# A change to a kernel

A Trainium2 kernel in Tile. Each change is traced through the code before it is run; then its result is given, and at the end why.

## The inputs

From the reference program:

~~~python
D_MODEL = 1024
BATCH = 1
SEQ = 512
DEPTH = 2
CHUNK = 64
SGU_GROUPS = 4
SGU_GROUP_DIM = 64
SGU_WIDTH = SGU_GROUPS * SGU_GROUP_DIM
SGU_BLOCK = 128
RET_HEADS = 4
RET_KDIM = 64
RET_VDIM = 64
POOL_WINDOWS = (2, 4, 8, 16)
POOL_GROUP_DIM = 64
POOL_WIDTH = 4 * POOL_GROUP_DIM
MLA_HEADS = 4
MLA_Q_RANK = 256
MLA_KV_RANK = 128
MLA_NOPE_DIM = 64
MLA_ROPE_DIM = 32
MLA_V_DIM = 64
Q_BLOCK = 128
ROPE_BASE = 10000.0
N_BRANCH = 4
BRANCH_WIDTH = 256
D_FF = 2816
PLE_DIM = 256
ALPHA = (2 * DEPTH) ** 0.25
BETA = (8 * DEPTH) ** -0.25
LN_EPS = 1e-5
RMS_EPS = 1e-6
GN_EPS = 1e-5
IN_SIZES = (SGU_WIDTH, SGU_WIDTH,
            RET_HEADS * RET_KDIM, RET_HEADS * RET_KDIM, RET_HEADS * RET_VDIM, RET_HEADS * RET_VDIM,
            POOL_WIDTH,
            MLA_Q_RANK, MLA_KV_RANK, MLA_ROPE_DIM,
            N_BRANCH * D_MODEL)
IN_COLS = sum(IN_SIZES)
kernel_name = 'hybrid_gated_streaming_block'
~~~

The reference program's inputs, by name, type and shape:

~~~text
x: float32 [1, 512, 1024]
p: float32 [2, 1, 512, 256]
positions: int32 [1, 512]
ffn1_up: float32 [2, 1024, 5632]
ffn1_down: float32 [2, 2816, 1024]
ln1_g: float32 [2, 1024]
ln1_b: float32 [2, 1024]
w_in: float32 [2, 1024, 6304]
sgu_ln_g: float32 [2, 256]
sgu_ln_b: float32 [2, 256]
sgu_w: float32 [2, 4, 128, 128]
sgu_b: float32 [2, 4, 128]
pool_w: float32 [2, 4, 64, 64]
pool_scale: float32 [2, 256]
mla_q_norm: float32 [2, 256]
mla_kv_norm: float32 [2, 128]
mla_w_uq: float32 [2, 256, 384]
mla_w_ukv: float32 [2, 128, 512]
w_branch: float32 [2, 4, 256, 1024]
w_out: float32 [2, 1024, 1024]
ln2_g: float32 [2, 1024]
ln2_b: float32 [2, 1024]
ffn2_up: float32 [2, 1024, 5632]
ffn2_down: float32 [2, 2816, 1024]
w_ple_gate: float32 [2, 1024, 1024]
w_ple: float32 [2, 256, 1024]
ln3_g: float32 [2, 1024]
ln3_b: float32 [2, 1024]
~~~

## The kernel

This version passes the check below. Parts that the changes do not touch are left out, as marked.

~~~python
import math
from contextlib import ExitStack
import numpy as np
import concourse.bass as bass
import concourse.tile as tile
from concourse import mybir
F32 = mybir.dt.float32
F32R = mybir.dt.float32r
I32 = mybir.dt.int32
AF = mybir.ActivationFunctionType
ALU = mybir.AluOpType
AX = mybir.AxisListType
PSUM = bass.MemoryType.PSUM
DRAM = bass.MemoryType.DRAM
P = 128
D = 1024
KD = D // P
SEQ = 512
NT = SEQ // P
DEPTH = 2
NFF = 22
ALPHA2 = 2.0 * float(np.float32((2 * DEPTH) ** 0.25))
CHUNKS = ((0, 6), (6, 12), (12, 18), (18, 22))
HT = SEQ // 2
HK = KD // 2
T2 = 7
# ... lines 27 to 31 left out
        self.gen, self.ready, self.done = gen, 0.0, False
class Weave:
# ... lines 34 to 41 left out
    def step(self, c):
        self.depth += 1
        try:
            wait = next(c.gen)
            c.ready = self.now + wait
# ... lines 47 to 50 left out
    def spawn(self, gen):
        c = Chain(gen)
        self.chains.append(c)
        self.step(c)
        return c
    def need(self, *cs):
        for c in cs:
            while not c.done:
                self.now = max(self.now, c.ready)
                self.step(c)
class Trunk:
    def __init__(self, tc, ctx, t):
# ... lines 63 to 65 left out
        self.ring = pool(name="ring", bufs=1)
        self.small = pool(name="small", bufs=4)
        self.dram = pool(name="dram", bufs=1, space=DRAM)
        self.psum = pool(name="psum", bufs=8, space=PSUM)
        c = self.const
        self.qh, self.ql = [c.tile([P, 7, HK, HT], F32R, tag=q, name=q) for q in ("qh", "ql")]
        self.z = [c.tile([P, D], F32, tag=f"z{i}", name=f"z{i}") for i in range(NT)]
# ... lines 73 to 79 stand in the diff
        return self.psum.tile(shape or [P, 512], F32, tag="b", name=name)
    def slot(self):
        self.nslot += 1
        p, n = (self.more, 2) if self.more and self.nslot % 7 > 4 else (self.ring, 5)
        return [p.tile([P, 1024], F32R, tag=q, name=q, bufs=n) for q in ("whi", "wlo")]
    def stage(self):
        self.nstage += 1
        p, n = (self.more, 3) if self.more and self.nstage % 8 > 4 else (self.ring, 5)
        return p.tile([P, 1024], F32, tag="stage", name="stage", bufs=n)
    def halves(self, src, n):
        h, lo = self.slot()
        self.split(h[:, :n], lo[:, :n], src[:, :n])
        return h, lo
    def weights(self, src, n=1024):
        s = self.stage()
        self.nc.sync.dma_start(out=s[:, :n], in_=src)
        return self.halves(s, n)
    def mm3(self, ps, lh, ll, rh, rl, start, stop, **more):
        mm = self.nc.tensor.matmul
        mm(ps, lh, rl, start=start, stop=False, **more)
        mm(ps, ll, rh, start=False, stop=False, **more)
        mm(ps, lh, rh, start=False, stop=stop, **more)
        self.w.tick(3 * max(ps.free_size() / 2370.0, 0.105))
    def mm(self, ps, l, r, start, stop):
        self.nc.tensor.matmul(ps, l, r, start=start, stop=stop)
# ... lines 105 to 108 left out
    def split(self, hi, lo, src):
        self.nc.scalar.copy(hi, src)
        self.nc.vector.tensor_tensor(lo, src, hi.bitcast(F32), op=ALU.subtract)
# ... lines 112 to 115 left out
    def open_more(self):
        self.extra = ExitStack()
        return self.extra.enter_context(self.tc.tile_pool(name="more", bufs=1, reuse_waits="tile"))
# ... lines 119 to 124 left out
    def begin(self, up, fp):
        v = self.nc.vector
        ws = [self.slot() for _ in range(4)]
        raw = [self.stage() for q in range(4)]
        ps = [self.bank("up") for _ in range(4)]
        warm = fp.tile([P, 2, SEQ], F32, tag="cc", name="warm", bufs=3)
        self.nc.vector.memset(warm, 0.0)
        warm = warm[:, 0].bitcast(F32R)
        for _ in range(12):
            self.nc.tensor.matmul(ps[3], warm[:, :P], warm, start=True, stop=True)
        xs = [fp.tile([P, HK, SEQ], F32, tag="h", name=f"x0_{q}", bufs=3) for q in range(2)]
        def part(w, q, k):
            c = 512 * (q // 2) + P * (k % HK)
            return w[2 * (q % 2) + k // HK][:, c:c + P]
        for kk in range(KD // 2):
            x = xs[kk // 2][:, 2 * (kk % 2):2 * (kk % 2) + 2, :]
            def weight(q):
                c = 512 * (q // 2) + 256 * (kk % 2)
                n, c = 2 * (q % 2) + kk // 2, slice(c, c + 256)
                self.nc.sync.dma_start(out=raw[n][:, c], in_=up[0][:, n, c])
                self.split(ws[n][0][:, c], ws[n][1][:, c], raw[n][:, c])
            weight(0)
            for j in range(2):
                k = 2 * kk + j
                self.nc.sync.dma_start(out=x[:, j, :], in_=self.t["xT"][:, k, :])
                sl = (slice(None), slice(0, 4, 3) if k < HK else slice(1, 3), k % HK, slice(None))
                self.split(self.qh[sl], self.ql[sl], x[:, j, :].rearrange("p (c n) -> p c n", c=2))
            for q in range(1, 4):
                weight(q)
        for kk in range(KD // 2):
# ... lines 155 to 164 stand in the diff
            v.tensor_tensor(t[0], b[0][0], b[0][1], op=ALU.subtract)
            self.combine(t, b[0][1], b[1][0], b[1][1])
            for c in range(4):
# ... lines 168 to 176 stand in the diff
        v = self.nc.vector
        v.tensor_tensor(t[2], b22, b12, op=ALU.subtract)
        v.scalar_tensor_tensor(t[1], t[0], -1.0, b22, op0=ALU.mult, op1=ALU.subtract)
        v.scalar_tensor_tensor(t[3], t[1], -1.0, b21, op0=ALU.mult, op1=ALU.subtract)
    def blocks(self, src, n):
        add = lambda o, x, y: self.nc.vector.tensor_tensor(o[:, :n], x[:, :n], y[:, :n], op=ALU.add)
        def get(q):
            s = self.stage()
            self.load(s[:, :n], src[:, q, :])
            return s
        early = (yield) or self.more is None
        a11 = get(0)
        yield self.halves(a11, n)
        a12 = get(1)
        yield self.halves(a12, n)
        if early:
            a11 = get(0)
# ... lines 194 to 206 left out
    def unit(self, src, n, tok, c11, c12, c22, early=False):
        nc = self.nc
        v = nc.vector
        sides, wide = (2, n // 4) if tok else (n // 512, HT)
        bank = lambda q: self.bank(q, [P, sides * wide])
        both = lambda ps: ps.rearrange("p (j n) -> p j n", j=sides)
        ws = self.blocks(src, n)
        next(ws)
        where = {"B11": 0, "B21": 1, "B22": 2, "T1": 3, "T2": 4, "T3": 5, "T4": 6}
        def product(ps, b, first, w):
            q = where[b]
            for j in range(sides):
                if tok and q < 2:
                    self.ready(j)
                for k in range(HK):
                    if tok:
                        s, c = slice(j * P, (j + 1) * P), slice(k * wide, (k + 1) * wide)
                        ops = self.qh[:, q, k, s], self.ql[:, q, k, s], w[0][:, c], w[1][:, c]
                    else:
                        c = slice(j * 512 + k * P, j * 512 + (k + 1) * P)
                        ops = w[0][:, c], w[1][:, c], self.qh[:, q, k, :], self.ql[:, q, k, :]
                    self.mm3(ps[:, j * wide:(j + 1) * wide], *ops, first and j == 0 and k == 0, k == HK - 1,
                             skip_group_check=True)
        X, Z = bank("sX"), bank("sZ")
        self.ready(*(range(NT // 2) if not tok else ()))
        product(X, "B11", True, ws.send(early))
        nc.scalar.copy(c11, both(X))
        product(Z, "B21", True, next(ws))
        v.tensor_tensor(c11, both(Z), c11, op=ALU.add)
        yield
        self.ready(*range(NT))
        Y = bank("sY")
        product(X, "T2", False, next(ws))
        nc.scalar.copy(c12, both(X))
        product(Y, "T1", True, next(ws))
        nc.scalar.copy(c22, both(Y))
        product(X, "T3", False, next(ws))
        v.scalar_tensor_tensor(c22, both(X), -1.0, c22, op0=ALU.mult, op1=ALU.subtract)
        product(Y, "B22", False, next(ws))
        v.tensor_tensor(c12, both(Y), c12, op=ALU.add)
        product(X, "T4", False, next(ws))
        yield both(X)
    def tok_unit(self, src, n, raw, early=False):
        w = n // 4
        u = self.unit(src, n, True, raw[:, 0:2, :w], raw[:, 2:4, :w], raw[:, 2:4, w:], early)
        next(u)
        yield
        self.nc.scalar.activation(raw[:, 0:2, w:], next(u), AF.Copy, scale=-1.0)
        yield
# ... lines 256 to 259 left out
    def trig(self, scratch):
# ... lines 261 to 273 left out
        A, B, C = two_pi * 2048, two_pi, 65536.0
        a1, a2, a3 = parts(A, 2, 12)
        b1, b2, b3 = parts(B, 2, 12)
        c1, c2, c3, c4 = parts(C - two_pi * round(C / two_pi), 3, 8)
# ... lines 278 to 331 left out
    def affine(self, gb, i):
        z, pin = self.z[i], self.tc.keep_in_program_order
        pin(self.nc.vector.tensor_tensor(z, z, gb[:, 0, :], op=ALU.mult))
        pin(self.nc.vector.tensor_tensor(z, z, gb[:, 1, :], op=ALU.add))
    def gains(self, l, which):
        gb = self.small.tile([P, 2, KD], F32, tag="gbT", name="gbT", bufs=2)
# ... lines 338 to 343 left out
    def norm_last(self, z, i, g, b):
# ... lines 345 to 349 left out
        for c in cols:
            nc.vector.scalar_tensor_tensor(z[:, c], z[:, c], mv[:, 0:1], g[:, c], op0=ALU.subtract, op1=ALU.mult)
# ... lines 352 to 354 left out
    def norm(self, z, i, gb, keep):
# ... lines 356 to 359 left out
        r = self.rstd(mv[:, 1:2], 4e-5, 1, "ln")
        nc.vector.scalar_tensor_tensor(nm, mv[:, 0:1], -1.0, r, op0=ALU.mult, op1=ALU.mult)
        for c in (slice(0, 512), slice(512, D)):
            nc.scalar.activation(z[:, c], z[:, c], AF.Identity, scale=r[:, 0:1], bias=nm[:, 0:1])
        if keep:
            self.aside(self.scratch[i], z)
        s = slice((i % 2) * P, (i % 2 + 1) * P)
        part = lambda x, q: x[:, q, :, s]
# ... lines 368 to 374 stand in the diff
                k = 4 * j + q
                self.transpose(ps[:, q, :], z[:, k * P:(k + 1) * P])
            for q in range(4):
# ... lines 378 to 402 stand in the diff
    def ffn(self, l, which, last):
        pool = lambda n: self.tc.tile_pool(name=f"{n}{l}{which}", bufs=1, reuse_waits="tile")
        if which == 2:
            with pool("ple") as pp:
                self.ple(l, self.z, pp)
        with pool("ffn") as fp:
            self.ffn_body(l, which, last, fp, self.z)
    def ffn_body(self, l, which, last, fp, z):
# ... lines 411 to 417 stand in the diff
        def finish(pr, cc, X, nb):
            nc.scalar.activation(cc, cc, AF.Silu)
            h[pr] = fp.tile([P, 2, 2, SEQ], F32R, tag="h", name="hp", bufs=3)
            v.scalar_tensor_tensor(side(cc[:, 0]), X, -1.0, side(cc[:, 0]), op0=ALU.mult, op1=ALU.mult)
            v.tensor_tensor(cc[:, 1], cc[:, 1], nb, op=ALU.mult)
            halves = lambda x: x.rearrange("p j (c n) -> p c j n", c=2)
            self.split(halves(h[pr][:, 0]), halves(h[pr][:, 1]), cc.rearrange("p c (j n) -> p c j n", j=2))
        def down(k0, k1, first):
            prs = range(k0 // 2, k1 // 2)
            for half in range(2):
                ps = [self.bank(f"dn{i}") for i in range(NT)]
                for pr in prs:
                    w = self.weights(dn[pr, half])
                    for i in range(NT):
                        for j in range(2):
                            s, m = slice(i * P, (i + 1) * P), slice(j * 512, (j + 1) * 512)
                            self.mm3(ps[i], h[pr][:, 0, j, s], h[pr][:, 1, j, s], w[0][:, m], w[1][:, m],
                                     2 * pr + j == k0, 2 * pr + j == k1 - 1)
                for i in range(NT):
                    zs = z[i][:, half * 512:(half + 1) * 512]
# ... lines 438 to 441 left out
        def down_last(k0, k1, gb):
            prs = range(k0 // 2, k1 // 2)
            self.nslot = 4
            ws = {(pr, half): self.weights(dn[pr, half]) for half in range(2) for pr in prs}
            self.ln = []
            for i in range(NT):
# ... lines 448 to 451 left out
                for half, pr in order:
# ... lines 453 to 455 left out
                    for j in range(2):
                        s, m = slice(i * P, (i + 1) * P), slice(j * 512, (j + 1) * 512)
                        self.mm3(ps[half], h[pr][:, 0, j, s], h[pr][:, 1, j, s], w[0][:, m], w[1][:, m],
                                 2 * pr + j == k0, 2 * pr + j == k1 - 1)
                    if pr == prs[-1]:
                        zs = z[i][:, half * 512:(half + 1) * 512]
                        v.tensor_tensor(zs, zs, ps[half], op=ALU.add)
                        self.stats(z[i], i, half)
                if last:
                    self.norm_last(z[i], i, gb[:, 0, :], gb[:, 1, :])
                else:
                    self.ln.append(self.w.spawn(self.norm(z[i], i, gb, which == 1)))
        def rows(at=l):
            gb = fp.tile([P, 2, D], F32, tag="h", name="gb", bufs=3)
            self.load_gb(gb, at, 3)
            return gb
        if which == 1 and l:
            gb = rows(l - 1)
        for ci, (k0, k1) in enumerate(CHUNKS):
            first, tail = ci == 0, ci == len(CHUNKS) - 1
# ... lines 476 to 500 stand in the diff
                down_last(k0, k1, gb)
            else:
                down(k0, k1, first)
    def lead(self, ps, h, fp):
        h[0] = fp.tile([P, 2, 2, SEQ], F32R, tag="h", name="hp", bufs=3)
        cc = fp.tile([P, 2, SEQ], F32, tag="cc", name="cc", bufs=3)
        for q in range(2):
            self.nc.scalar.activation(cc[:, q], ps[2 * q], AF.Silu)
            self.nc.vector.tensor_tensor(cc[:, q], cc[:, q], ps[2 * q + 1], op=ALU.mult)
# ... lines 510 to 520 stand in the diff
            for i in range(NT):
                s = slice(i * P, (i + 1) * P)
                pw = self.bank("pw")
                for k in range(2):
# ... lines 525 to 544 stand in the diff
        tt = pool.tile([P, 2, nh, half], F32, tag="t2", name="rt", bufs=T2)
        t1, t2 = tt[:, 0], tt[:, 1]
        x1, x2, o1, o2 = x[:, :, :half], x[:, :, half:], o[:, :, :half], o[:, :, half:]
        v = self.nc.vector
        v.tensor_tensor(t1, x2, s, op=ALU.mult)
        v.tensor_tensor(t2, x1, s, op=ALU.mult)
        v.tensor_tensor(o1, x1, c, op=ALU.mult)
        v.tensor_tensor(o2, x2, c, op=ALU.mult)
        v.tensor_tensor(o1, o1, t1, op=ALU.subtract)
        v.tensor_tensor(o2, o2, t2, op=ALU.add)
    def to_feature(self, y, src, i):
        ps = self.bank("yT", [P, 2, P])
        for k in range(2):
            self.transpose(ps[:, k, :], src[:, k * P:(k + 1) * P])
        sl = (slice(None), slice(0, 2), slice(i * P, (i + 1) * P))
        self.split(y[0][sl], y[1][sl], ps)
    def mix(self, l):
        nc, t, tc = self.nc, self.t, self.tc
        spawn, need = self.w.spawn, self.w.need
        with ExitStack() as outer:
# ... lines 565 to 569 left out
            def branch(b, y, first=False, final=None):
                v = nc.vector
                for q in range(2):
                    wb = self.weights(t["wbr"][l, b, q])
                    G = op.tile([P, 4, SEQ], F32, tag="gate", name="gate")
                    a, c = slice(0, HT), slice(HT, SEQ)
                    u = self.unit(t["wg"][l, b, q], 1024, False, G[:, 0:2, a], G[:, 0:2, c], G[:, 2:4, c])
                    next(u)
                    nc.scalar.activation(G[:, 2:4, a], next(u), AF.Tanh, scale=-0.5)
                    nc.scalar.activation(G[:, 0:2, :], G[:, 0:2, :], AF.Tanh, scale=0.5)
                    nc.scalar.activation(G[:, 2:4, c], G[:, 2:4, c], AF.Tanh, scale=0.5)
                    for j in range(4):
                        f = 4 * q + j
                        ps = self.bank("br")
                        for k in range(2):
                            m = slice((2 * j + k) * P, (2 * j + k + 1) * P)
                            self.mm3(ps, wb[0][:, m], wb[1][:, m], y[0][:, k, :], y[1][:, k, :], k == 0, k == 1)
                        out = accs[f] if first else G[:, j, :]
                        v.scalar_tensor_tensor(out, G[:, j, :], 1.0, ps, op0=ALU.add, op1=ALU.mult)
                        if not first:
                            v.tensor_tensor(accs[f], accs[f], G[:, j, :], op=ALU.add)
# ... lines 591 to 618 stand in the diff
                    raw[q] = cp.tile([P, NT, 512], F32, tag="big8", name=q, bufs=3)
                    for u in self.tok_unit(t["w" + q][l], 1024, raw[q]):
                        pass
                need(c3[0])
                need(*c3[1])
                y1 = pair(1)
                c1 = self.retention(l, cp, y1, raw["qk"], raw["vg"])
                branch(3, y3)
                need(c1[0])
                need(*c1[1])
            z = self.z
            with tc.tile_pool(name=f"tail{l}", bufs=1, side="right", reuse_waits="tile") as mp:
                mg = mp.tile([P, 2, KD, SEQ], F32R, tag="mg", name="mg")
                gb = mp.tile([P, 2, D], F32, tag="gb", name="gb")
                self.load_gb(gb, l, 1)
# ... lines 634 to 637 left out
                more = self.open_more()
                for half in range(2):
# ... lines 640 to 645 left out
                    def add(i):
                        zs = z[i][:, half * 512:(half + 1) * 512]
                        nc.vector.scalar_tensor_tensor(zs, zs, ALPHA2, ps[i], op0=ALU.mult, op1=ALU.add)
                        self.stats(z[i], i, half)
                    late = range(4 - LATE, 4) if half else []
                    for pr in range(4 - len(late)):
                        w = self.weights(t["wo"][l, pr, half])
                        for i in range(NT):
                            mm(pr, w, i)
                    for i in range(0 if half else NT):
                        self.affine(gb, i)
                    if half:
                        self.more, self.nslot, self.ln = more, 4, []
                    ws = {pr: self.weights(t["wo"][l, pr, half]) for pr in late}
                    for i in range(NT):
                        for pr in late:
                            mm(pr, ws[pr], i)
# ... lines 663 to 671 stand in the diff
        kpe = cp.tile([P, NT, P], F32, tag="swT", name="kpe")[:, :, :32]
        vs = cp.tile([P, NT, 4, 64], F32, tag="t4", name="vs", bufs=1)
        def heads(i, ps):
            s = slice(i * P, (i + 1) * P)
            ss = self.small.tile([P, 2], F32, tag="ss", name="ss")
            cn = cp.tile([P, 384], F32, tag="t2", name="cn", bufs=T2)
# ... lines 678 to 684 left out
            self.rope(kpe[:, i:i + 1, :], ps[:, 384:416].unsqueeze(1), i, 16, 32, cp, 1)
            yield 5.5
            pt = self.bank("cT", [P, 3, P])
            for k in range(3):
                self.transpose(pt[:, k, :], cn[:, k * P:(k + 1) * P])
            ch = cp.tile([P, 3, P], F32R, tag="t2", name="ch", bufs=T2)
            cl = cp.tile([P, 3, P], F32R, tag="t2", name="cl", bufs=T2)
# ... lines 692 to 701 left out
            qs = cp.tile([P, 4, 96], F32, tag="t2", name="qs", bufs=T2)
# ... lines 703 to 707 left out
            ks = cp.tile([P, 4, 96], F32, tag="t2", name="ks", bufs=T2)
# ... lines 709 to 719 left out
            yt = cp.tile([P, 4, 64], F32, tag="t2", name="yt", bufs=T2)
# ... lines 721 to 723 left out
        def attend(ready):
# ... lines 725 to 728 left out
            for step in range(len(items) + 2):
                if step < len(items):
# ... lines 731 to 741 left out
                    pr = cp.tile([P, SEQ], F32, tag="t2", name="pr", bufs=T2)
                    nc.scalar.activation(pr[:, :n], sc[:, :n], AF.Exp, bias=mx, accum_out=sm[:, h:h + 1])
                    a.append((i, h, pr))
                if bq:
# ... lines 746 to 749 left out
                    if h == 3:
                        fin.append(self.w.spawn(finish(i, pv, sm)))
                if step >= 1 and step <= len(items):
                    i, h, pr = a.pop(0)
                    n = (i + 1) * P
                    pt = self.bank("prT")
                    for j in range(i + 1):
                        self.transpose(pt[:, j * P:(j + 1) * P], pr[:, j * P:(j + 1) * P])
                    pT = cp.tile([P, SEQ], F32, tag="t2", name="pT", bufs=T2)
                    v.tensor_copy(pT[:, :n], pt[:, :n])
                    bq.append((i, h, pT))
                yield 3.0
        fin = []
# ... lines 763 to 770 stand in the diff
        v = nc.vector
        dec = cp.tile([P, 4, P], F32, tag="swT", name="dec")
        dk = cp.tile([P, 3, 4], F32, tag="dk", name="dk")
        st = cp.tile([P, 4, P], F32, tag="sgb", name="state")
# ... lines 775 to 782 left out
        def per_head(j):
            return dk[:, j, :].unsqueeze(2).to_broadcast([P, 4, 64])
        def heads(i):
            x = qk[:, i].rearrange("p (h d) -> p h d", d=64)
            self.rope(x, x, i, 32, 0, cp, 8)
            yield 3.0
        ready = [self.w.spawn(heads(i)) for i in range(NT)]
        def finish(i, o, far):
            yt = cp.tile([P, 4, 64], F32, tag="t2", name="yt", bufs=T2)
# ... lines 792 to 806 left out
        def attend():
            yield 2.0
            for i in range(NT):
                self.w.need(ready[i])
                x = qk[:, i]
                kz = cp.tile([P, 4, P], F32, tag="t2", name="kz", bufs=T2)
                qf = cp.tile([P, 2, P], F32, tag="t2", name="qf", bufs=T2)
# ... lines 814 to 822 left out
                    ke = cp.tile([P, 4, 64], F32, tag="t2", name="ke", bufs=T2)
# ... lines 824 to 829 left out
                sd = cp.tile([P, 4, P], F32, tag="t2", name="sd", bufs=T2)
# ... lines 831 to 836 left out
                if i < 3:
                    kv = self.bank("rkv", [P, 2, P])
                    for pr in range(2):
                        c = slice(pr * P, (pr + 1) * P)
                        self.mm(kv[:, pr, :], ke[:, c], vg[:, i, c], True, True)
                    for pr in range(2):
                        for e in range(2):
                            c = slice(64 * e, 64 * e + 64)
                            if i:
                                v.scalar_tensor_tensor(st[i % 2][c, pr, c], st[(i - 1) % 2][c, pr, c], dk[c, 2, pr:pr + 1],
                                                       kv[c, pr, c], op0=ALU.mult, op1=ALU.add)
                            else:
                                v.tensor_copy(st[i][c, pr, c], kv[c, pr, c])
                yield 3.0
                o = self.bank("ro", [P, 4, 64])
                for h in range(4):
                    self.mm(o[:, h, :], sd[:, h, :], vg[:, i, h * 64:(h + 1) * 64], True, True)
                fin.append(self.w.spawn(finish(i, o, far)))
# ... lines 855 to 861 stand in the diff
        gb = cp.tile([P, 4, P], F32, tag="sgb", name="sgb").rearrange("p (a c) b -> p a (c b)", a=2)
        bs = cp.tile([P, 4], F32, tag="sbs", name="sbs")
        self.aside(wT, t["sgu_wT"][l])
        nc.gpsimd.affine_select(wT, wT, pattern=[[0, 4], [1, P]], base=0, channel_multiplier=-1,
                                compare_op=ALU.is_ge, fill=0.0)
# ... lines 867 to 874 stand in the diff
            nc.scalar.activation(sq, ps, AF.Square)
            v.tensor_scalar(sq, sq, 0.044715, 1.0, op0=ALU.mult, op1=ALU.add)
            v.tensor_tensor(sq, sq, xh, op=ALU.mult)
            nc.scalar.activation(sq, sq, AF.Tanh, scale=2.0 * GELU_C)
            v.scalar_tensor_tensor(uv[:, i, :], sq, 1.0, xh, op0=ALU.add, op1=ALU.mult)
            st = self.small.tile([P, 6], F32, tag="sst", name="sst")
            mv = self.small.tile([P, 2], F32, tag="smv", name="smv")
            vv = uv[:, i, 256:]
            v.bn_stats(st, vv)
            v.bn_aggr(mv, st)
            r = self.rstd(mv[:, 1:2], 1e-5, 1, "sg")
            v.scalar_tensor_tensor(vv, vv, mv[:, 0:1], gb[:, 0, :], op0=ALU.subtract, op1=ALU.mult)
            v.scalar_tensor_tensor(vv, vv, r[:, 0:1], gb[:, 1, :], op0=ALU.mult, op1=ALU.add)
        def mixing():
            yield 14.0
            ys = cp.tile([P, NT, 256], F32, tag="t4", name="ys", bufs=1)
            for g in range(4):
                ps = self.bank("smx", [P, NT, 64])
                self.mm(ps, wT[:, g, :], uv[:, :, 256 + g * 64:256 + (g + 1) * 64], True, True)
                v.scalar_tensor_tensor(ys[:, :, g * 64:(g + 1) * 64], ps, bs[:, g:g + 1],
                                       uv[:, :, g * 64:(g + 1) * 64], op0=ALU.add, op1=ALU.mult)
            yield 6.0
            for i in range(NT):
# ... lines 898 to 911 stand in the diff
        nc.gpsimd.memset(wp, 0.0)
        for gi in range(4):
            q = slice((gi % 2) * 64, (gi % 2 + 1) * 64)
            self.aside(wp[q, gi // 2, q], t["pool_w"][l, gi])
        psc = cp.tile([P, 2], F32, tag="psc", name="psc")
# ... lines 917 to 927 stand in the diff
                cur, nxt, sh = nxt, (s2 if nxt is s1 else s1), sh * 2
            v.tensor_tensor(nxt[64:, 16:], cur[64:, 16:], cur[64:, 16 - sh:16 - sh + SEQ], op=ALU.add)
            v.tensor_copy(nxt[:64, 16:], cur[:64, 16:])
            pl = cp.tile([P, SEQ], F32, tag="t2", name="ppl", bufs=T2)
            v.scalar_tensor_tensor(pl, nxt[:, 16:], inv[:, m, 16:17], z[:, 16:], op0=ALU.mult, op1=ALU.subtract)
            v.tensor_tensor(pl[:, :16], nxt[:, 16:32], inv[:, m, :16], op=ALU.mult)
            v.tensor_tensor(pl[:, :16], pl[:, :16], z[:, 16:32], op=ALU.subtract)
            yield 13.0
            po = self.bank("ppo")
            self.mm(po, wp[:, m, :], pl, True, True)
# ... lines 938 to 944 stand in the diff
            for l in range(DEPTH):
                self.ffn(l, 1, False)
                self.extra.close()
                self.more = None
# ... lines 949 to 954 left out
def shape_constants():
    freq = np.concatenate([
        (10000.0 ** (-(np.arange(0, d, 2, dtype=np.float32) / np.float32(d)).astype(np.float64))).astype(np.float32)
        for d in (64, 32)])
    gamma = 1.0 - 2.0 ** (-5.0 - np.arange(4))
    j, i = np.arange(P)[:, None], np.arange(P)[None, :]
# ... lines 961 to 968 left out
        for half in range(2):
# ... lines 970 to 973 left out
def layout(a):
# ... lines 975 to 982 left out
    def stat(w, nm):
        lead, nk = w.shape[:-2], w.shape[-2] // P
        n = len(lead)
        w = w.reshape(*lead, nk, P, nm, P)
        w = w.transpose(*range(n), n + 2, n + 1, n, n + 3)
        return w.reshape(*lead, nm, P, nk * P)
    def mov(w, n):
        k, m = w.shape[-2], w.shape[-1]
        w = w.reshape(L, k // (2 * P), 2, P, m // n, n)
        return w.transpose(0, 1, 4, 3, 2, 5).reshape(L, k // (2 * P), m // n, P, 2 * n)
    for q in (1, 2):
        w = a[f"ffn{q}_up"].reshape(L, 2, 4, P, 2, NFF // 2, 2, P)
        o[f"up{q}"] = w.transpose(0, 5, 3, 4, 1, 6, 2, 7).reshape(L, NFF // 2, P, 4, D)
        o[f"dn{q}"] = mov(a[f"ffn{q}_down"], 512)
    w = a["w_in"]
    def feat(w, sides):
        lead = w.shape[:-2]
        w = w.reshape(*lead, 2, HK, P, 2, sides, P)
        n = len(lead)
        w = w.transpose(*range(n), n + 2, n + 3, n, n + 4, n + 1, n + 5)
        return w.reshape(*lead, P, 4, sides * 512)
    def tok(w):
# ... lines 1005 to 1020 stand in the diff
    o["sgu_wT"] = a["sgu_w"].transpose(0, 3, 1, 2)
    o["sgu_bT"] = a["sgu_b"].transpose(0, 2, 1)
    o["pool_w"] = a["pool_w"]
    o["pool_sT"] = a["pool_scale"].reshape(L, 2, P).transpose(0, 2, 1)
    ln = np.stack([np.stack([a[f"ln{q}_{k}"] for k in "gb"], 1) for q in (1, 2, 3)], 1)
    o["lnT"] = ln.reshape(L, 3, 2, KD, P).transpose(0, 1, 4, 2, 3)
# ... lines 1027 to 1030 left out
    return {k: np.ascontiguousarray(v) for k, v in o.items()}
# ... lines 1032 to 1043 left out
~~~

## The check

Each version is built for the chip and then run in the instruction-level simulator with its race detector on. The run must end, and the outputs must be finite and agree with the reference within bounds. A version can fail by a data race, a semaphore race, a deadlock, NaN or inf, wrong values, a read of memory that it has not written, or a refusal by the build. The simulator fills memory that was never written with NaN and refuses most reads of bytes that still belong to an earlier tile. Tile gives a tile its slot at its first write; tiles of one tag take their slots in the order in which the code first writes them, while other ready work may be reordered; a deadlock over slots is found when the kernel is built.

## Change 1, to the kernel above

~~~diff
--- before.py
+++ after.py
@@ -73,7 +73,7 @@
         self.ident = c.tile([P, P], F32, tag="ident", name="ident")
         self.mhalf = c.tile([P, 8], F32, tag="mhalf", name="mhalf")
         self.st, self.ln = {}, []
-        self.more, self.room, self.nslot, self.nstage = None, None, 0, 0
+        self.more, self.nslot, self.nstage = None, 0, 0
         self.scratch = [self.dram.tile([P, D], F32, tag=f"xs{i}", name=f"xs{i}") for i in range(NT)]
         self.w = Weave()
     def bank(self, name, shape=None):
@@ -155,10 +155,10 @@
             for q, p in enumerate(ps):
                 for k in (2 * kk, 2 * kk + 1):
                     for c in range(2):
-                        n = ((0, 3), (1, 2))[k // HK][c]
+                        h, lo = self.x(k, c)
                         self.mm3(p[:, c * HT:(c + 1) * HT], part([w[0] for w in ws], q, k),
-                                 part([w[1] for w in ws], q, k), self.qh[:, n, k % HK, :],
-                                 self.ql[:, n, k % HK, :], k == 0 and c == 0, k == KD - 1, skip_group_check=True)
+                                 part([w[1] for w in ws], q, k), h, lo, k == 0 and c == 0, k == KD - 1,
+                                 skip_group_check=True)
         for j in range(0, HK, 2):
             b = [[xs[r][:, j:j + 2, c * HT:(c + 1) * HT] for c in range(2)] for r in range(2)]
             t = self.sums(2)
@@ -168,9 +168,6 @@
                 self.split(self.qh[:, 3 + c, j:j + 2, :], self.ql[:, 3 + c, j:j + 2, :], t[c])
         return ps
     def sums(self, nk):
-        if self.room is not None:
-            t = self.room().rearrange("p c (k n) -> p c k n", k=nk)
-            return [t[:, c] for c in range(4)]
         a, b = [self.stage().rearrange("p (c k n) -> p c k n", c=2, k=nk) for _ in range(2)]
         return [a[:, 0], b[:, 0], a[:, 1], b[:, 1]]
     def combine(self, t, b12, b21, b22):
@@ -368,7 +365,6 @@
         def put(q, src):
             self.split(part(self.qh, q), part(self.ql, q), src)
         yield 6.5
-        banks = []
         for j in range(2):
             ps = self.bank("lnT", [P, 4, P])
             for q in range(4):
@@ -378,25 +374,45 @@
                 k = 4 * j + q
                 nc.scalar.activation(ps[:, q, :], ps[:, q, :], AF.Identity, scale=gb[:, 0, k:k + 1],
                                      bias=gb[:, 1, k:k + 1])
-            banks.append(ps)
-            if i < NT // 2:
-                put(j, ps)
-                yield 1.0
-        if i < NT // 2:
-            return
-        self.w.need(self.ln[i - NT // 2])
-        b12, b22 = banks
-        t = self.sums(HK)
-        nc.scalar.copy(t[2], b12)
-        nc.vector.tensor_tensor(t[0], part(self.ql, 0).bitcast(F32), b12, op=ALU.subtract)
-        nc.vector.tensor_tensor(t[0], t[0], part(self.qh, 0).bitcast(F32), op=ALU.add)
-        put(2, b22)
-        self.combine(t, t[2], part(self.qh, 1).bitcast(F32), b22)
-        put(4, t[1])
-        put(3, t[0])
-        put(5, t[2])
-        nc.vector.tensor_tensor(t[3], t[3], part(self.ql, 1).bitcast(F32), op=ALU.subtract)
-        put(6, t[3])
+            put(j if i < NT // 2 else 3 - j, ps)
+            yield 1.0
+    def right_sums(self, t):
+        v, sub, add = self.nc.vector, ALU.subtract, ALU.add
+        (h11, l11), (h21, l21), (h22, l22), (h12, l12) = [
+            (self.qh[:, q].bitcast(F32), self.ql[:, q].bitcast(F32)) for q in range(4)]
+        t1, t2, t3, t4 = t
+        def put(q, src):
+            self.split(self.qh[:, q], self.ql[:, q], src)
+        v.tensor_tensor(t1, h11, h12, op=sub)
+        v.tensor_tensor(t1, t1, l12, op=sub)
+        v.tensor_tensor(t1, t1, l11, op=add)
+        v.scalar_tensor_tensor(t2, t1, -1.0, h22, op0=ALU.mult, op1=sub)
+        v.tensor_tensor(t2, t2, l22, op=sub)
+        put(4, t2)
+        v.tensor_tensor(t3, h22, h12, op=sub)
+        v.tensor_tensor(t3, t3, l12, op=sub)
+        v.tensor_tensor(t3, t3, l22, op=add)
+        put(5, t3)
+        v.scalar_tensor_tensor(t4, t2, -1.0, h21, op0=ALU.mult, op1=sub)
+        v.tensor_tensor(t4, t4, l21, op=sub)
+        put(6, t4)
+        put(3, t1)
+    def four(self, tiles):
+        return [q.rearrange("p (k n) -> p k n", k=HK) for q in tiles]
+    def x(self, k, c):
+        q = ((0, 3), (1, 2))[k // HK][c]
+        return self.qh[:, q, k % HK, :], self.ql[:, q, k % HK, :]
+    def tok_proj(self, name, src, n):
+        ws = [self.weights(src[pr], 2 * n) for pr in range(4)]
+        for i in range(NT):
+            self.ready(i)
+            s = slice((i % 2) * P, (i % 2 + 1) * P)
+            ps = self.bank(name)
+            for k in range(KD):
+                w, m = ws[k // 2], slice((k % 2) * n, (k % 2 + 1) * n)
+                h, lo = self.x(k, i // 2)
+                self.mm3(ps[:, :n], h[:, s], lo[:, s], w[0][:, m], w[1][:, m], k == 0, k == KD - 1)
+            yield i, ps
     def ready(self, *toks):
         if self.ln:
             self.w.need(*(self.ln[i] for i in toks))
@@ -411,7 +427,7 @@
         nc, t = self.nc, self.t
         v = nc.vector
         up, dn = t[f"up{which}"][l], t[f"dn{which}"][l]
-        lead = 2 if l == 0 and which == 1 else 0
+        lead = 2 if which == 1 else 0
         alpha = ALPHA2 if which == 1 else None
         h = {}
         side = lambda q: q.rearrange("p (j n) -> p j n", j=2)
@@ -476,25 +492,35 @@
             if tail:
                 gb = rows() if last else self.gains(l, 1 if which == 1 else 3)
             if first and lead:
-                self.lead(self.begin(up, fp), h, fp)
+                if l == 0:
+                    ps = self.begin(up, fp)
+                else:
+                    ws = [self.weights(up[0][:, q, :]) for q in range(4)]
+                    ps = [self.bank("up") for _ in range(4)]
+                    for c in range(2):
+                        self.ready(2 * c, 2 * c + 1)
+                        for q, p in enumerate(ps):
+                            for k in range(KD):
+                                w, m = ws[2 * (q % 2) + k // HK], 512 * (q // 2) + P * (k % HK)
+                                xh, xl = self.x(k, c)
+                                self.mm3(p[:, c * HT:(c + 1) * HT], w[0][:, m:m + P], w[1][:, m:m + P], xh, xl,
+                                         k == 0 and c == 0, k == KD - 1, skip_group_check=True)
+                    self.right_sums(self.four([self.stage() for _ in range(4)]))
+                self.lead(ps, h, fp)
                 k0 = lead
             units = []
-            early = first and not lead and which == 1
             for tt in range(k0, k1, 2):
                 cc = fp.tile([P, 2, SEQ], F32, tag="cc", name="cc", bufs=3)
                 nb = fp.tile([P, SEQ], F32, tag="nb", name="nb", bufs=2)
-                u = self.unit(up[tt // 2], 1024, False, side(cc[:, 0]), side(cc[:, 1]), side(nb), early)
+                u = self.unit(up[tt // 2], 1024, False, side(cc[:, 0]), side(cc[:, 1]), side(nb))
                 units.append((tt, u, cc, nb))
-                if early:
-                    next(u)
             for tt, u, cc, nb in units:
-                if lead and tt == 2 * lead:
+                if lead and l == 0 and tt == 2 * lead:
                     self.constants(z[3])
                     self.load_rows(t["x"])
-                if not early:
-                    next(u)
+                next(u)
                 finish(tt // 2, cc, next(u), nb)
-                for i in {0: (0, 1), 2: (2, 3)}.get(tt, ()) if early else ():
+                for i in range(NT) if lead and l and tt == 2 else ():
                     self.affine(gb, i)
             k0 = CHUNKS[ci][0]
             if tail:
@@ -510,11 +536,9 @@
         self.split(h[0][:, 0], h[0][:, 1], cc)
     def ple(self, l, z, pp):
         nc, t = self.nc, self.t
-        raw = [pp.tile([P, NT, 512], F32, tag=f"raw{q}", name="praw") for q in range(2)]
         pws = [pp.tile([P, NT, 512], F32, tag=f"pws{q}", name="pws") for q in range(2)]
         gb = pp.tile([P, 2, D], F32, tag="gb", name="gb")
         self.load_gb(gb, l, 2)
-        us = []
         for half in range(2):
             ph, pl = [q.rearrange("p (k n) -> p k n", k=2) for q in self.weights(t["pT"][l])]
             wp = self.weights(t["wple"][l, half])
@@ -525,20 +549,16 @@
                     m = slice(k * 512, (k + 1) * 512)
                     self.mm3(pw, ph[:, k, s], pl[:, k, s], wp[0][:, m], wp[1][:, m], k == 0, k == 1)
                 nc.scalar.copy(pws[half][:, i, :], pw)
-            u = self.tok_unit(t["wpg"][l, half], 1024, raw[half], True)
-            next(u)
-            us.append(u)
         for half in range(2):
-            next(us[half])
-            for i in range(NT if half == 0 else 0):
-                self.affine(gb, i)
-            r = raw[half]
-            nc.scalar.activation(r[:, 2:], r[:, 2:], AF.Tanh, scale=0.5)
-            nc.scalar.activation(r[:, :2], r[:, :2], AF.Tanh, scale=0.5)
-            for i in (2, 3, 0, 1):
-                nc.vector.scalar_tensor_tensor(r[:, i], r[:, i], 1.0, pws[half][:, i], op0=ALU.add, op1=ALU.mult)
+            for i, pg in self.tok_proj("pg", t["wpg"][l, :, half], 512):
+                if half == 0:
+                    self.affine(gb, i)
+                tg = pp.tile([P, 512], F32, tag="tg", name="tg", bufs=2)
+                nc.scalar.activation(tg, pg, AF.Tanh, scale=0.5)
+                nc.vector.scalar_tensor_tensor(tg, tg, 1.0, pws[half][:, i], op0=ALU.add, op1=ALU.mult)
                 zs = z[i][:, half * 512:(half + 1) * 512]
-                nc.vector.scalar_tensor_tensor(zs, zs, ALPHA2, r[:, i], op0=ALU.mult, op1=ALU.add)
+                nc.vector.scalar_tensor_tensor(zs, zs, ALPHA2, tg, op0=ALU.mult, op1=ALU.add)
+        self.right_sums(self.four([self.stage() for _ in range(4)]))
     def rope(self, o, x, i, half, col, pool, nh):
         c = self.cos[:, i, col:col + half].unsqueeze(1).to_broadcast([P, nh, half])
         s = self.sin[:, i, col:col + half].unsqueeze(1).to_broadcast([P, nh, half])
@@ -591,28 +611,16 @@
                         if final is not None:
                             self.split(final[:, 0, f, :], final[:, 1, f, :], accs[f])
             with tc.tile_pool(name=f"chain{l}", bufs=1, reuse_waits="tile") as cp:
-                self.room = lambda: op.tile([P, 4, SEQ], F32, tag="gate", name="sums")
-                zs = [cp.tile([P, 16 + SEQ], F32, tag="t2", name=f"pz{m}", bufs=T2) for m in range(2)]
-                uv = cp.tile([P, NT, 512], F32, tag="big8", name="uv", bufs=3)
-                ml = cp.tile([P, NT, 416], F32, tag="big8", name="mlap", bufs=3)
-                u0 = self.tok_unit(t["wuv"][l], 1024, uv, True)
-                u3 = self.tok_unit(t["wm"][l], 832, ml, True)
-                u2 = self.pool_unit(l, zs)
-                for u in (u0, u3, u2):
-                    next(u)
-                self.ready(*range(NT))
-                self.room = None
                 y2, y0 = pair(2), pair(0)
-                next(u2)
-                c2 = self.pooling(l, cp, y2, zs)
-                next(u0)
-                c0 = self.sgu(l, cp, y0, uv)
-                next(u3)
+                c0 = self.sgu(l, cp, y0)
+                c2 = self.pooling(l, cp, y2)
+                self.mla_begin(l, cp)
+                self.right_sums(self.four(self.z))
                 need(*c2)
                 branch(2, y2, True)
                 need(c0)
                 y3 = pair(3)
-                c3 = self.mla(l, cp, y3, ml)
+                c3 = self.mla(l, cp, y3)
                 branch(0, y0)
                 raw = {}
                 for q in ("qk", "vg"):
@@ -663,9 +671,14 @@
                         add(i)
                         if half:
                             self.ln.append(spawn(self.norm(z[i], i, gT, False)))
-    def mla(self, l, cp, y, raw):
+    def mla_begin(self, l, cp):
+        self.ml = cp.tile([P, NT, 416], F32, tag="big8", name="mlap", bufs=3)
+        for i, ps in self.tok_proj("mlap", self.t["wm"][l], 416):
+            self.nc.scalar.copy(self.ml[:, i], ps[:, :416])
+    def mla(self, l, cp, y):
         nc, t = self.nc, self.t
         v = nc.vector
+        raw = self.ml
         gn = cp.tile([P, 4, P], F32, tag="sgb", name="gn").rearrange("p a b -> p (a b)")[:, :384]
         self.aside(gn[:, :256], t["mla_q_norm"][l].partition_broadcast(P))
         self.aside(gn[:, 256:], t["mla_kv_norm"][l].partition_broadcast(P))
@@ -763,8 +776,7 @@
         up = []
         qT = cp.tile([P, 4, SEQ], F32, tag="big8", name="qT", bufs=3)
         kT = cp.tile([P, 4, SEQ], F32, tag="big8", name="kT", bufs=3)
-        ready = [self.w.spawn(heads(i, raw[:, i])) for i in (2, 3, 0, 1)]
-        ready = [ready[i] for i in (2, 3, 0, 1)]
+        ready = [self.w.spawn(heads(i, raw[:, i])) for i in range(NT)]
         return self.w.spawn(attend(ready)), fin
     def retention(self, l, cp, y, qk, vg):
         nc, t = self.nc, self.t
@@ -855,7 +867,7 @@
                 yield 1.0
         fin = []
         return self.w.spawn(attend()), fin
-    def sgu(self, l, cp, y, uv):
+    def sgu(self, l, cp, y):
         nc, t = self.nc, self.t
         v = nc.vector
         wT = cp.tile([P, 4, P], F32, tag="swT", name="swT")
@@ -867,8 +879,8 @@
         self.aside(gb[:, 0, :], t["sgu_ln_g"][l].partition_broadcast(P))
         self.aside(gb[:, 1, :], t["sgu_ln_b"][l].partition_broadcast(P))
         self.aside(bs, t["sgu_bT"][l])
-        for i in range(NT):
-            ps = uv[:, i, :]
+        uv = cp.tile([P, NT, 512], F32, tag="big8", name="uv", bufs=3)
+        for i, ps in self.tok_proj("suv", t["wuv"][l], 512):
             xh = cp.tile([P, 512], F32, tag="t2", name="sxh", bufs=T2)
             sq = cp.tile([P, 512], F32, tag="t2", name="ssq", bufs=T2)
             nc.scalar.activation(xh, ps, AF.Copy, scale=0.5)
@@ -898,14 +910,7 @@
                 self.to_feature(y, ys[:, i, :], i)
                 yield 1.0
         return self.w.spawn(mixing())
-    def pool_unit(self, l, zs):
-        part = lambda m, c: zs[m][:, 16 + c * HT:16 + (c + 1) * HT].unsqueeze(1)
-        u = self.unit(self.t["wp"][l], 512, False, part(0, 0), part(0, 1), part(1, 1), True)
-        next(u)
-        yield
-        self.nc.scalar.activation(part(1, 0), next(u), AF.Copy, scale=-1.0)
-        yield
-    def pooling(self, l, cp, y, zs):
+    def pooling(self, l, cp, y):
         nc, t = self.nc, self.t
         v = nc.vector
         wp = cp.tile([P, 2, P], F32, tag="pw", name="pw")
@@ -917,11 +922,13 @@
         inv = cp.tile([P, 2, 17], F32, tag="pinv", name="pinv")
         self.aside(psc, t["pool_sT"][l])
         self.aside(inv, t["pool_inv"])
-        def windows(m, z):
+        def windows(m, ps):
+            z = cp.tile([P, 16 + SEQ], F32, tag="t2", name="pz", bufs=T2)
             s1 = cp.tile([P, 16 + SEQ], F32, tag="t2", name="ps1", bufs=T2)
             s2 = cp.tile([P, 16 + SEQ], F32, tag="t2", name="ps2", bufs=T2)
             for q in (z, s1, s2):
                 nc.gpsimd.memset(q[:, :16], 0.0)
+            nc.scalar.copy(z[:, 16:], ps)
             cur, nxt, sh = z, s1, 1
             for step in range(1 + 2 * m):
                 v.tensor_tensor(nxt[:, 16:], cur[:, 16:], cur[:, 16 - sh:16 - sh + SEQ], op=ALU.add)
@@ -938,7 +945,18 @@
             hi, lo = y[0][:, m, :], y[1][:, m, :]
             nc.scalar.activation(hi, po, AF.Copy, scale=psc[:, m:m + 1])
             v.scalar_tensor_tensor(lo, po, psc[:, m:m + 1], hi.bitcast(F32), op0=ALU.mult, op1=ALU.subtract)
-        return [self.w.spawn(windows(m, zs[m])) for m in range(2)]
+        cs = []
+        for m in range(2):
+            w = self.weights(t["wp"][l, m])
+            ps = self.bank("pp")
+            self.ready(*range(NT))
+            for c in range(2):
+                for k in range(KD):
+                    q = slice(k * P, (k + 1) * P)
+                    self.mm3(ps[:, c * HT:(c + 1) * HT], w[0][:, q], w[1][:, q], *self.x(k, c),
+                             k == 0 and c == 0, k == KD - 1, skip_group_check=True)
+            cs.append(self.w.spawn(windows(m, ps)))
+        return cs
     def run(self):
         with self.tc.manual_schedule(engines={mybir.EngineType.PE}):
             self.more = self.open_more()
@@ -1005,16 +1023,16 @@
         m = w.shape[-1] // 2
         w = w.reshape(L, 2, HK, P, 2, m).transpose(0, 3, 4, 1, 2, 5)
         return w.reshape(L, P, 4, HK * m)
-    o["wuv"] = tok(w[:, :, 0:512])
+    o["wuv"] = mov(w[:, :, 0:512], 512)[:, :, 0]
     o["wqk"] = tok(w[:, :, 512:1024])
     o["wvg"] = tok(w[:, :, 1024:1536])
-    o["wp"] = feat(w[:, :, 1536:1792], 1)
-    o["wm"] = tok(w[:, :, 1792:2208])
+    o["wp"] = stat(w[:, :, 1536:1792], 2)
+    o["wm"] = mov(w[:, :, 1792:2208], 416)[:, :, 0]
     o["wg"] = feat(w[:, :, 2208:].reshape(L, D, 8, 512).transpose(0, 2, 1, 3), 2).reshape(L, 4, 2, P, 4, D)
     o["wbr"] = (stat(a["w_branch"], KD).reshape(L, 4, 2, 4, P, 256).transpose(0, 1, 2, 4, 3, 5)
                 .reshape(L, 4, 2, P, D))
     o["wo"] = mov(a["w_out"], 512)
-    o["wpg"] = np.stack([tok(a["w_ple_gate"][:, :, q * 512:(q + 1) * 512]) for q in range(2)], 1)
+    o["wpg"] = mov(a["w_ple_gate"], 512)
     o["wple"] = mov(a["w_ple"], 512)[:, 0]
     o["w_uq"] = a["mla_w_uq"].reshape(L, 2, P, 384).transpose(0, 2, 1, 3).reshape(L, P, 768)
     o["w_ukv"] = a["mla_w_ukv"]
~~~

### Trace

1. Hunks in order.
 - `self.room` goes; `sums` uses stages only.
 - `begin` reads operands through `self.x(k, c)`.
 - `norm` writes B12 and B22 directly, without sums.
 - New `right_sums`, `four`, `x`, `tok_proj`.
 - `ffn_body`: `lead = 2` for both layers of `which == 1`; four "up" banks, four weight slots, four stages for l=1; affine moves to tt == 2.
 - `ple`: "raw" tiles go, tag "tg" (bufs=2) comes; then `right_sums` on stages.
 - `mix`: `right_sums(self.four(self.z))`; sgu, pooling and mla take projections from `tok_proj` or bank "pp".
 - `mla` head order becomes 0..3. `layout` re-lays wuv, wp, wm, wpg.

2. Does the slot map agree everywhere? `begin` fills `slice(0, 4, 3) if k < HK else slice(1, 3)`: for k<4, c=0 is slot 0 and c=1 slot 3; for k>=4, slots 1 and 2. `x` uses `((0, 3), (1, 2))[k // HK][c]`, the same. `norm` uses `put(j if i < NT // 2 else 3 - j, ps)`: i=0,1 write slots 0 and 1; i=2,3 with j=0 write slot 3, with j=1 slot 2. Columns `(i % 2) * P` cover 256. All four slots are full after four chains.

3. Is `right_sums` the same algebra? `begin` gives t0=B11-B12, t1=-t0-B22, t2=B22-B12, t3=-t1-B21, in slots 3 to 6. The new lines give t1=h11-h12-l12+l11, t2=-t1-h22-l22, t3=h22-h12-l12+l22, t4=-t2-h21-l21, put in 3, 4, 5, 6 respectively. Slot 3 holds B12, so an early write would ruin t3. `put(3, t1)` is the last line, and t1 itself is never overwritten. Each subtraction names both halves. Shapes: a stage [P,1024] becomes [P,4,256], matching `self.qh[:, q]`.

4. Which products need B12, and do all of them come before slot 3 is replaced? In `mix`, sgu, pooling and `mla_begin` use `x` and precede `right_sums`; `branch` and `tok_unit` use `unit`, which reads T1 from slot 3, and follow. In `ple` both halves of `tok_proj` precede it. In `ffn_body` for l=1 the c loop finishes first. For l=0 `begin` does its own. Every unit after a norm therefore meets a `right_sums`. Tile orders these accesses by the program's order.

5. Is a norm chain finished before its slots are read? `tok_proj` calls `self.ready(i)` before each token block; block i reads only the columns chain i wrote. Pooling calls `self.ready(*range(NT))`. The FFN calls `self.ready(2 * c, 2 * c + 1)`; c=0 reads slots 0 and 1, written by chains 0 and 1. The dropped `self.w.need(self.ln[i - NT // 2])` protected sums that no longer happen there.

6. Layouts. `mov(w, 512)` gives (L, 4, m/512, P, 1024) with column j*512+n for row chunk 2pr+j. `t["wpg"][l, :, half]` is [4,P,1024]; `src[pr]` is [P,1024]; `ws[k // 2]` with `(k % 2) * n` matches. wm: 2*416=832, and `weights(src[pr], 2 * n)` loads and splits exactly 832 columns; `ps[:, :416]` is what is copied. wp: `stat(..., 2)` gives (L,2,P,8*128), read at k*P. up: 4 = 2*gate + row half and D = 512*pair member + 128*k, which is `ws[2 * (q % 2) + k // HK]` at `512 * (q // 2) + P * (k % HK)`. `lead` takes ps[2q] as gate, consistent.

7. PSUM flags in "pp" and "up": the `mm3` calls set start only at `k == 0 and c == 0`. The c=1 columns 256..511 then begin without start. The Trainium skill's page on PSUM says first_mm clears the bits of the whole bank, so a later group on disjoint columns overwrites at first and then adds. Every partition is covered. `tok_proj` is a plain group with start at k=0, at most 512 columns, one bank.

8. Could the l=1 lead starve banks? Four "up" banks are first written at c=0, then chains 2 and 3 may want two lnT banks each: 8 at most, and each lnT is released by its own split. No wait runs backwards.

9. Weight slots: four are held by `tok_proj` or the lead. Ring has 5, more has 2; four consecutive allocations take at most four from ring. Earlier slots are consumed by matmuls earlier in the PE order. Stages: four at once from ring 5 / more 3, first written t1, t2, t3, t4. These fit in any phase.

10. Tag "h" (bufs=3) at l=1: gb, h[0] from `lead`, h[1] at tt=2 fill it. Does h[2] wait for ever? Affine runs for all i at tt == 2, before `finish` for tt=4, and needs only z and gb. gb is then free and h[2] proceeds. Tag "cc": the lead, tt=2, tt=4, three tiles. The affine precedes `down`, which is the next to change z.

11. Tag "t2" (7): windows(0) writes z, s1, s2, pl; windows(1) the same. The eighth, pl1, needs a release: z0's readers all precede the `yield 13.0` of windows(0). The sgu's xh and sq die within each trip. pl0 waits for a "ppo" matmul, which `need(*c2)` brings, and nothing between takes "t2" behind it in a cycle. Bytes read: columns 0..15 by the memsets, 16 on by `nc.scalar.copy(z[:, 16:], ps)`.

12. Tag "big8" (3): uv, ml, qT, then kT into uv's slot after `need(c0)`. Heads in order 0..3 hold the same tiles as in order 2,3,0,1; `ready[i]` indexes correctly. Some heads lines are left out.

13. Is z free as scratch in `mix`? `norm` with keep runs `self.aside(self.scratch[i], z)` before; overwriting z waits on that DMA read by Tile's tracking. The restore would stand in lines 634 to 637, left out; the accumulators' home too. Nothing printed between reads z's old value, and the scratch copy exists only for which == 1, just where `mix` follows.

14. `ple`: `affine(gb, i)` occurs once per i at half 0, before either zs update; tg is written by Tanh from PSUM, then combined with pws, whose copies come first. Space falls: two 8 KiB raws go, 4 KiB of tg come. Operands: one PSUM input per DVE operation (`xl`, `hi` are SBUF); gpsimd touches SBUF only.

15. Weighing. No fault was followed to a failure. The riskiest new access is the scratch use of z in `right_sums(self.four(self.z))`, closed by the prior `self.aside(self.scratch[i], z)`, with its reload unseen; next is slot 3's overwrite, closed by `put(3, t1)` standing last. The forecast is a pass, with residual risk in slot order among chains.

Verdict before the run: it passes the check (chance of passing: 85 in 100).

### Result

The version passed the check. It also gave the right result on a Trainium2 chip.

## Why change 1 passed

A near version deadlocked:

~~~text
DeadlockException: Deadlock detected!
Tile stage_13174 (needed by I-13175, InstDMACopy from kernel.py::113) is waiting for a slot of tag 'stage' (without tag= or offset=, a tile's tag is its name) of pool 'more' (bufs=3); all of that tag's slots are held by stage_12885, stage_12916, stage_12948.
Tile hp_12448 (needed by I-12451, InstTensorCopy from kernel.py::110) is waiting for a slot of tag 'h' of pool 'ffn11' (bufs=3); all of that tag's slots are held by gb_11700, hp_11989, hp_12220.
[cut]
~~~

From that version to this one:

~~~diff
--- before.py
+++ after.py
@@ -521,5 +521,5 @@
                 next(u)
                 finish(tt // 2, cc, next(u), nb)
-                for i in {2: (0, 1), 4: (2, 3)}.get(tt, ()) if lead and l else ():
+                for i in range(NT) if lead and l and tt == 2 else ():
                     self.affine(gb, i)
             k0 = CHUNKS[ci][0]
~~~

The place that decides is tag "h" (bufs=3) in the first chunk of layer 1. `gb = rows(l - 1)` takes one slot, `self.lead` writes `h[0]`, and `finish` at tt=2 writes `h[1]`. At tt=4 `finish` writes a fourth tile, so gb must be released first. `for i in range(NT) if lead and l and tt == 2 else ():` puts all four `self.affine(gb, i)` calls, the readers of gb there, in front of that `finish`.

The near version left tokens 2 and 3 for tt=4, after the `finish` that writes `h[2]`. Its message fits: hp_12448 of pool 'ffn11' waits on 'h', held by gb_11700, hp_11989 and hp_12220. The waiting copy, at kernel.py::110, is by the printed numbering `self.nc.scalar.copy(hi, src)` in `split`. Affine is wrapped in `keep_in_program_order`, so its last two calls likely could not pass the vector subtraction of that same split, which needs the copy. The stage_13174 wait is likely a consequence further on; the message is cut.

The deciding rule, that a slot is taken at first write and freed only after its tile's accesses, comes from the stated Tile behaviour and the message. The chip run of this version was right; the near version gave no program.

The trace in hindsight. Step 10 decided it: it counted gb, h[0] and h[1] as filling the three slots, and saw that affine "runs for all i at tt == 2, before `finish` for tt=4". The near version's deadlock bears out exactly that order.



Step 9's "These fit in any phase" was asserted rather than traced through every phase, and step 8's eight-bank bound was argued without the omitted lines; the pass settles both for this build. Step 12 rested in part on left-out heads lines, and step 13 on the unseen reload of z in left-out lines; the correct outputs in the check and on the chip close those doubts for this case.

To carry over. When a change moves reads of a tile that shares a slot tag with later tiles, count the tag's slots and check that its last read stands, in program order, before the first write of the tile that needs its slot, above all where those reads are pinned to program order.
